# A change to a kernel

A Trainium2 kernel in raw Bass. Each change is traced through the code before it is run; then its result is given, and at the end why.

## The inputs

From the reference program:

~~~python
D_MODEL = 1024
BATCH = 1
SEQ = 512
DEPTH = 1
DEC_BATCH = 8
DEC_SEQ = 8
PAST_LEN = 4096
PAGE_SIZE = 128
GLA_HEADS = 4
GLA_DK = (D_MODEL // 2) // GLA_HEADS
GLA_DV = D_MODEL // GLA_HEADS
GLA_GATE_RANK = 16
GLA_TAU = 16.0
HGRN_EXPAND = 128
HGRN_HEADS = D_MODEL // HGRN_EXPAND
HGRN_DV = D_MODEL // HGRN_HEADS
LB_FLOOR = 1e-20
D_FF = ((8 * D_MODEL // 3 + 255) // 256) * 256
CHUNK = 64
EPS = 1e-6
SPLIT_SIZES = (
    GLA_HEADS * GLA_DK,
    GLA_HEADS * GLA_DK,
    GLA_HEADS * GLA_DV,
    GLA_HEADS * GLA_DV,
    GLA_GATE_RANK,
    HGRN_HEADS * HGRN_EXPAND,
    HGRN_HEADS * HGRN_EXPAND,
    HGRN_HEADS * HGRN_DV,
    HGRN_HEADS * HGRN_DV,
    D_MODEL,
    D_MODEL,
)
D_IN = sum(SPLIT_SIZES)
kernel_name = "gla_hgrn2_parallel_decoder_step"
_drawn_inputs = setup_inputs
def setup_inputs(seed: int = 0) -> dict:
    key = jax.random.key(seed)
    ks = jax.random.split(key, 16)
    f32 = jnp.float32
    nrm = lambda k, s, sc: jax.random.normal(k, s, f32) * sc
    gain = lambda k, s: 1.0 + 0.05 * jax.random.normal(k, s, f32)
    return {
        "x_prompt": nrm(ks[0], (BATCH, SEQ, D_MODEL), 1.0),
        "x_sample": nrm(ks[1], (DEC_BATCH, DEC_SEQ, D_MODEL), 1.0),
        "state_gla": nrm(ks[2], (DEPTH, DEC_BATCH, GLA_HEADS, GLA_DK, GLA_DV), 0.5),
        "state_hgrn": nrm(ks[3], (DEPTH, DEC_BATCH, HGRN_HEADS, HGRN_EXPAND, HGRN_DV), 0.5),
        "norm_mix_pre": gain(ks[4], (DEPTH, D_MODEL)),
        "norm_mix_post": gain(ks[5], (DEPTH, D_MODEL)),
        "norm_ffn_pre": gain(ks[6], (DEPTH, D_MODEL)),
        "norm_ffn_post": gain(ks[7], (DEPTH, D_MODEL)),
        "w_in": nrm(ks[8], (DEPTH, D_MODEL, D_IN), D_MODEL ** -0.5),
        "gla_w_lr2": nrm(ks[9], (DEPTH, GLA_GATE_RANK, GLA_HEADS * GLA_DK), GLA_GATE_RANK ** -0.5),
        "gla_b_lr": nrm(ks[10], (DEPTH, GLA_HEADS * GLA_DK), 0.1),
        "gla_onorm": gain(ks[11], (DEPTH, GLA_DV)),
        "hgrn_lb": nrm(ks[12], (DEPTH, HGRN_HEADS * HGRN_EXPAND), 0.5),
        "hgrn_onorm": gain(ks[13], (DEPTH, HGRN_DV)),
        "w_out": nrm(ks[14], (DEPTH, D_MODEL, D_MODEL), D_MODEL ** -0.5),
        "w_ffn_in": nrm(jax.random.fold_in(ks[15], 0), (DEPTH, D_MODEL, 2 * D_FF), D_MODEL ** -0.5),
        "w_ffn_out": nrm(jax.random.fold_in(ks[15], 1), (DEPTH, D_FF, D_MODEL), D_FF ** -0.5),
    }
def setup_inputs(seed=0):
    import zlib
    import numpy as np
    out = dict(_drawn_inputs(seed))
    spreads = {}
    factors = {}
    for name, (base, spread) in spreads.items():
        noise = np.random.default_rng([zlib.crc32(name.encode()), seed]).standard_normal(out[name].shape)
        drawn = base * np.exp(spread * noise) if base else spread * noise
        out[name] = __import__('jax').numpy.asarray(drawn.astype(out[name].dtype))
    for name, factor in factors.items():
        out[name] = (out[name] * factor).astype(out[name].dtype)
    return out
~~~

## The kernel

This version passes the check below. Parts that the changes do not touch are left out, as marked.

~~~python
from contextlib import ExitStack
import concourse.bass as bass
import concourse.mybir as mybir
ALU = mybir.AluOpType
ACT = mybir.ActivationFunctionType
F32 = mybir.dt.float32
F32R = mybir.dt.float32r
I32 = mybir.dt.int32
P = 128
D = 1024
KT = D // P
TP, NB, SL = 512, 8, 8
TS = NB * SL
T = TP + TS
HT = T // 2
C = 128
NC = TP // C
NT = NC + 1
# ... lines 19 to 25 left out
STRIP = 32
# ... lines 27 to 36 left out
NU = len(UNITS)
V0, GATE0 = 6, 10
V_ORDER = (0, 1, 4, 2, 3)
V_BANK = {0: 2, 1: 3, 4: 4, 2: 0, 3: 1}
UB = 1 + G * NU
UC = UB + D // P
HALF = D // 2
KPAIRS = FT // 2
# ... lines 45 to 48 left out
SET = ((6, 7, 2, 3), (0, 1, 4, 5))
F_BANK = {(0, 4): 6, (0, 0): 7, (0, 1): 2, (0, 2): 3, (0, 3): 0, (1, 4): 1, (1, 0): 4, (1, 1): 5, (1, 2): 6, (1, 3): 7}
PRODUCTS = {"p1": ("a11", "u0"), "p2": ("a12", "d0"), "p3": ("a11", "u1"), "p4": ("a12", "d1"),
            "p5": ("a21", "u0"), "p6": ("a22", "d0"), "p7": ("a21", "u1"), "p8": ("a22", "d1"),
            "m1": ("a11", "b11"), "m2": ("a12", "b21"), "m3": ("s4", "b22"), "m4": ("a22", "t4"),
# ... lines 54 to 60 stand in the diff
BANK = {"p1": 0, "p2": 0, "p3": 1, "p4": 1, "p5": 2, "p6": 2, "p7": 3, "p8": 3, "m1": 0, "m2": 0, "m5": 1, "m3": 1, "m6": 2, "m7": 3, "m4": 3}
STARTS = ("p1", "p3", "p5", "p7", "m1", "m5", "m6", "m7")
FIRST = {(0, "w0"): 1, (0, "w1"): 2, (1, "w1"): 3, (1, "w0"): 4}
GROUPS = ("g0", "g3", "g2", "g1")
GROUP_OF = {"u0": ("w0", 0), "d0": ("w0", 1), "u1": ("w1", 0), "d1": ("w1", 1), "b11": ("g0", 0), "b21": ("g0", 1), "t2": ("g3", 0), "t4": ("g3", 1), "b22": ("g1", 0), "t1": ("g2", 0), "t3": ("g2", 1)}
# ... lines 66 to 80 left out
NRAW, NSPL = 2, 3
# ... lines 82 to 91 left out
NO, PLACE, USES = {}, {}, [0, 0]
# ... lines 93 to 104 left out
def build(nc, x_prompt, x_sample, state_gla, state_hgrn, norm_mix_pre, norm_mix_post, norm_ffn_pre,
# ... lines 106 to 108 left out
    def sb(name, shape, dt=F32, on=None):
        return (on or keep).enter_context(nc.sbuf_tensor(name, shape, dt))
    def sem(name):
        return keep.enter_context(nc.semaphore(name))
    x_hi = sb("x_hi", [P, KT, T], F32R)
    x_lo = sb("x_lo", [P, KT, T], F32R)
    w_raw_t = sb("w_raw_t", [P, NRAW, KT, P])
    w_hi_t = sb("w_hi_t", [P, NSPL, KT, P], F32R)
    w_lo_t = sb("w_lo_t", [P, NSPL, KT, P], F32R)
    ident = sb("ident", [P, P])
    eps_c = sb("eps_c", [P, 1])
# ... lines 120 to 126 stand in the diff
    def out_bank(half, c):
        return ps[:, OUT_BANK[half][c], :]
    def slot(j, name):
        first = 4 + 2 * PLACE[j, name][0]
        return ps[:, first:first + 2, :].rearrange("p a b -> p (a b)")
# ... lines 132 to 180 left out
    m_hi = sem("m_hi")
    m_lo = sem("m_lo")
    v2 = lambda w: w.rearrange("o (k p) n -> p (o k) n", p=P)
    win_v, wout_v, wf1_v, wf2_v = v2(w_in), v2(w_out), v2(w_ffn_in), v2(w_ffn_out)
    xp_v = x_prompt.rearrange("o (c p) d -> c p (o d)", p=P)
    xs_v = x_sample.rearrange("b t d -> (b t) d")
    yp_v = y_prompt.rearrange("o (c p) d -> c p (o d)", p=P)
    ys_v = y_sample.rearrange("b t d -> (b t) d")
    tok = lambda c: P if c < NC else TS
# ... lines 190 to 192 left out
    def load_unit(eng, u, src, nk=KT):
        eng.dma_start(w_raw_t[:, u % NRAW, 0:nk, :], src).then_inc(w_raw[u % NRAW], 16)
    def rows(t):
        return t.rearrange("p k n -> p (k n)").rearrange("p (a n) -> p a n", a=2)
    def load_out(eng, u):
        half, kp = divmod(u - UB, KT // 2)
        eng.dma_start(rows(w_raw_t[:, u % NRAW, :, :]),
                      wout_v[:, 2 * kp:2 * kp + 2, half * HALF:(half + 1) * HALF]).then_inc(w_raw[u % NRAW], 16)
# ... lines 201 to 209 left out
    def split_hi(u, nk=KT):
        nc.scalar.activation(w_hi_t[:, u % NSPL, 0:nk, :], w_raw_t[:, u % NRAW, 0:nk, :],
                             ACT.Copy).then_inc(w_hi, 1)
    def split_lo(u, nk=KT):
        nc.vector.tensor_tensor(w_lo_t[:, u % NSPL, 0:nk, :], w_raw_t[:, u % NRAW, 0:nk, :],
                                w_hi_t[:, u % NSPL, 0:nk, :].bitcast(F32), ALU.subtract).then_inc(w_lo, 1)
    def unit_passes(u, out, hi, lo, nk=KT, first=True, last=True, ready=None):
        todo = [(w, x, k) for k in range(nk) for w, x in ((w_lo_t, hi), (w_hi_t, lo), (w_hi_t, hi))]
# ... lines 218 to 226 left out
    merged = sb("merged", [P, KT, T])
    sa = ExitStack()
    A = lambda name, shape, dt=F32: sb(name, shape, dt, sa)
# ... lines 230 to 235 left out
    E2_at = nc.sbuf_base
    E2 = A("E2", [P, 2, T])
    B = A("B", [P, 3, T])
    Z = A("Z", [P, 3, T])
    K_at = nc.sbuf_base
    K = A("K", [P, 3, T])
    glr = A("glr", [4 * GR, T])
    wlr4 = A("wlr4", [4 * GR, GH * P])
    mask = A("mask", [P, NL, C // 2])
    k_t_at = nc.sbuf_base
    k_t = A("k_t", [P, NT, 3 * P])
    v_t = A("v_t", [P, NT, 4 * P])
    sp_t = A("sp_t", [P, NC, 4 * P])
    ssg = h_t[:, 0:2, :].rearrange("p a (b v) -> p (a b) v", v=DVG)
    ssh = h_t[:, 2:4, :].rearrange("p a (b h v) -> p (a b) h v", h=2, v=P)
    blr4 = A("blr4", [P, GH])
    ones = A("ones", [P, P])
    ones_r = A("ones_r", [P, P], F32R)
    rowm = A("rowm", [P, 2 * NB])
    tick = A("tick", [1, 1])
# ... lines 256 to 262 stand in the diff
    for L in (2, 4, 8, 16, 32, 64, 128):
        blocks = (T if L <= SL else TP) // L
        over[L] = B[:, :, :].rearrange("p a b -> p (a b)")[:, at:at + 3 * blocks].rearrange("p (h n) -> p h n", h=3)
        at += 3 * blocks
    assert at <= 3 * T
    xt = [h_t[:, c, :] for c in range(NT)]
    gains = O[:, :, :].rearrange("p a b -> p (a b)")[:, 0:D].rearrange("p (k n) -> p k n", k=KT)
    gain_rows = ps[:, 6:8, :].rearrange("p a b -> p (a b)")
    glr_out = ps[:, 4:6, 0:HT]
    def turned_x(c):
# ... lines 273 to 279 stand in the diff
    def sqo(j, d):
        return E2[:, d, :] if d < 2 else norm_rows(j)[d - 2]
    def rs(j, h):
        return norm_rows(j)[(2, 0, 1)[h]]
    def rs_two(j):
        return Q[:, 0:2, :] if j == G - 1 else k_flat[:, 0:2 * T].rearrange("p (a t) -> p a t", a=2)
    def in_parts(j):
        return j < G - 1
    def square_part(j, h, hi):
        if h == 0:
            return E2_round[:, 1 if hi else 0, :]
        return K_round[:, h, :] if hi else k_t_round[:, h - 1, :]
    def summed(j):
        return 3 * (j + 1) if in_parts(j) else 3 * (G - 1) + 1
    def out_w(u, hi):
        if u - UB in (3, 4, 5, 7):
            return (xe_hi if hi else xe_lo)[:, {3: 0, 4: 1, 5: 2, 7: 0}[u - UB], 0:D].rearrange("p (a n) -> p a n", a=2)
        slot = (UB + 1 if u == UB + 6 else u) % NSPL
        return rows((w_hi_t if hi else w_lo_t)[:, slot, :, :])
    def out_hi(act, u):
        act.wait_ge(w_raw[u % NRAW], loaded(u))
        act.activation(out_w(u, True), rows(w_raw_t[:, u % NRAW, :, :]), ACT.Copy).then_inc(w_hi, 1)
    def out_lo(dve, u):
        dve.wait_ge(w_hi, u + 1)
        dve.tensor_tensor(out_w(u, False), rows(w_raw_t[:, u % NRAW, :, :]), out_w(u, True).bitcast(F32), ALU.subtract).then_inc(w_lo, 1)
# ... lines 305 to 314 stand in the diff
        n, w = (2, DVG) if i < 2 else (4, P)
        return [(4 * g + (2 * i if i < 2 else 0) + a, 512 * g + a * w) for a in range(n) for g in range(2)]
    def ss_rows(i, b):
        first = TS * (i % 2) + 32 * (b // 4)
        return slice(first, first + 32)
    def second(ap, L):
        return ap.rearrange("p (n b) -> p n b", b=2 * L)[:, :, L:2 * L]
    E2_round = nc.alloc_sbuf_tensor_at("E2_round", [P, 2, T], F32R, offset=E2_at)
    K_round = nc.alloc_sbuf_tensor_at("K_round", [P, 3, T], F32R, offset=K_at)
    k_t_round = nc.alloc_sbuf_tensor_at("k_t_round", [P, 3, T], F32R, offset=k_t_at)
    sa.close()
    a32 = sb("a32", [P, FT, T])
    xe_hi = sb("xe_hi", [P, 3, 2 * T], F32R)
    xe_lo = sb("xe_lo", [P, 3, 2 * T], F32R)
    w2_hi = sb("w2_hi", [P, 12, P], F32R)
    w2_lo = sb("w2_lo", [P, 12, P], F32R)
    work = sb("work", [P, 5 * T])
# ... lines 332 to 334 left out
    part = sb("part", [P, 2, NT])
# ... lines 336 to 338 left out
    def _(sp):
        sp.dma_start(gain[:, 0, :], norm_mix_pre).then_inc(gain_in, 16)
        for c in range(NT):
            sp.dma_start(xt[c][0:tok(c), :], xp_v[c] if c < NC else xs_v).then_inc(x_in[c], 16)
        load_unit(sp, 0, win_v[:, :, GLR:GLR + P])
        load_unit(sp, 1, win_v[:, :, UNITS[0][0]:UNITS[0][0] + P])
        for t, v in ((gain[:, 1, :], hgrn_lb),
                     (onm[:, 0:2], gla_onorm), (onm[:, 2:3], hgrn_onorm), (blr4[:, :], gla_b_lr),
                     *((wlr4[i * GR:(i + 1) * GR, :], gla_w_lr2.rearrange("o r d -> (o r) d")) for i in range(4))):
            sp.dma_start(t, v).then_inc(small, 16)
        for j in range(G):
            for n, (col, width, t) in enumerate(UNITS):
# ... lines 351 to 353 left out
                sp.wait_ge(w_lo, u)
                if col == "v":
                    load_values(sp, u, j, t)
                else:
                    first = j * width + col + t * P
                    load_unit(sp, u, win_v[:, :, first:first + P])
        for u in range(UB, UB + 5):
            sp.wait_ge(w_lo, u)
            load_out(sp, u)
    @block.gpsimd
    def _(pool):
        n = 0
        for t in (ident, ones, mask, rowm):
            ins = nc.gpsimd.memset(t[:], 0.0 if t is ident else 1.0)
            ins.then_inc(consts, 1)
# ... lines 369 to 378 left out
        nc.gpsimd.tensor_tensor(w_hi_t[:, 0, :, GR:2 * GR], w_raw_t[:, 0, :, 0:GR], w_hi_t[:, 0, :, 0:GR].bitcast(F32),
                                ALU.subtract).then_inc(low_s, 1)
# ... lines 381 to 385 left out
        nc.gpsimd.tensor_tensor(w_lo_t[:, 1, :, :], w_raw_t[:, 1, :, :], w_hi_t[:, 1, :, :].bitcast(F32), ALU.subtract).then_inc(w_lo, 1)
# ... lines 387 to 404 left out
        nc.gpsimd.tensor_tensor(rowm[:, 0:NB], rowm[:, 0:NB], rowm[:, NB:2 * NB], ALU.add).then_inc(consts, 1)
# ... lines 406 to 415 left out
        def store_states(j):
# ... lines 417 to 424 left out
            if in_parts(j):
                pool.wait_ge(sq_hi, j + 1)
                for h in (1, 2):
                    nc.gpsimd.tensor_tensor(square_part(j, h, False), norm_rows(j)[h - 1], square_part(j, h, True).bitcast(F32),
                                            ALU.subtract).then_inc(sq_lo, 1)
# ... lines 430 to 432 left out
        def add_squares(j):
            pool.wait_ge(o_sq, j * 4 + 2)
            nc.gpsimd.tensor_tensor(E2[:, 0, :], E2[:, 0, :], E2[:, 1, :], ALU.add).then_inc(sq_sum, 1)
            if in_parts(j):
# ... lines 437 to 439 left out
                nc.gpsimd.tensor_tensor(square_part(j, 0, False), E2[:, 0, :], square_part(j, 0, True).bitcast(F32),
                                        ALU.subtract).then_inc(sq_sum, 1)
        load_states(0)
        pool.wait_ge(x_hi_s, NT)
        nc.gpsimd.tensor_copy(x_both[:, :, 0:TS], x_hi[:, :, TP:T].bitcast(F32)).then_inc(both_s, 1)
        pool.wait_ge(x_lo_s, NT)
        nc.gpsimd.tensor_copy(x_both[:, :, TS:P], x_lo[:, :, TP:T].bitcast(F32)).then_inc(both_s, 1)
# ... lines 447 to 452 left out
    def _(act):
        act.preload_act_table_set("natural_log_exp_and_others")
        act.wait_ge(setup, SETUP)
        for i in range(NT + 2):
            if i < NT:
# ... lines 458 to 463 left out
                act.activation(stat[0:n, 1, i:i + 1], stat[0:n, 1, i:i + 1], ACT.Exp, scale=-0.5).then_inc(squared, 1)
            if i >= 2:
                c = i - 2
                act.wait_ge(turned, c + 1)
                act.activation(x_hi[:, :, tokens(c)], turned_x(c), ACT.Copy).then_inc(x_hi_s, 1)
# ... lines 469 to 477 left out
        act.activation(halves(glr[:, :]), glr_out[0:4 * GR], ACT.Copy).then_inc(unit_free, 1)
# ... lines 479 to 481 left out
        def freed(ins, j, name):
            ins.then_inc(step_free[PLACE[j, name][0]], 1)
        def evacuate(j, n):
            src = proj(j * NU + n + 1)
            act.wait_ge(unit_done, j * NU + n + 2)
            if n < 2:
                act.activation(halves(Z[:, 1 + n, :]), src, ACT.Copy).then_inc(unit_free, 1)
            elif n == 2:
                act.activation(halves(K[:, 0, :]), src, ACT.Copy).then_inc(unit_free, 1)
# ... lines 491 to 493 left out
            elif n % 2 == 0:
                act.wait_ge(gate_s, j * 4 + (n - GATE0) // 2 + 1)
                act.activation(halves(E2[:, 0, :]), src, ACT.Sigmoid).then_inc(unit_free, 1)
            else:
                act.activation(halves(E2[:, 1, :]), src, ACT.Sigmoid)
                act.activation(halves(Gt[:, (n - GATE0) // 2, :]), src, ACT.Copy).then_inc(unit_free, 1)
                act.drain().then_inc(gate_in, 1)
        def spread(h):
            for b in range(NB):
                ins = act.activation(kblk[h][:, b, :], k_t[:, NC, h * P:(h + 1) * P], ACT.Copy, scale=rowm[:, b:b + 1])
            ins.then_inc(kblk_s, 1)
        def values(j, i):
# ... lines 506 to 510 left out
            if c < NC:
                ins = act.activation(v_t[:, c, :], ps[:, V_BANK[c], :], ACT.Copy)
                if i == 1:
                    ins.then_inc(unit_free, 3)
                if i == NT - 1:
                    ins.then_inc(unit_free, 1)
            else:
                act.activation(v_swap_t[0:TS, :], ps[TS:P, V_BANK[c], :], ACT.Copy)
                act.activation(v_swap_t[TS:P, :], ps[0:TS, V_BANK[c], :], ACT.Copy).then_inc(v_swap, 1)
        def output(j, d):
            freed(act.activation(O[:, d, :], step(j, f"o{d}")[:, 0:T], ACT.Copy), j, f"o{d}")
        def squares(j, d0):
# ... lines 523 to 526 left out
            if d0 == 2 and in_parts(j):
                for h in (1, 2):
                    ins = act.activation(square_part(j, h, True), norm_rows(j)[h - 1], ACT.Copy)
                ins.then_inc(sq_hi, 1)
        def norm(j, heads):
            for h in heads:
                s = step(j, f"norm{h}")
                freed(act.activation(halves(rs(j, h)), s.rearrange("p (a b) -> p a b", a=2)[:, :, 0:HT], ACT.Ln, scale=1.0 / (DVG if h == 0 else P), bias=eps_c[:, :]), j, f"norm{h}")
# ... lines 535 to 537 left out
        def decays(j):
            s = step(j, "decay")
            freed(act.activation(halves(Z[:, 0, :]), s.rearrange("p (a b) -> p a b", a=2)[:, :, 0:HT],
                                 ACT.Identity, bias=blr4[:, j:j + 1]), j, "decay")
            act.drain()
            act.activation(T3[:, :, :], Z[:, :, :], ACT.Abs)
            act.drain()
            act.activation(T3[:, :, :], T3[:, :, :], ACT.Exp, scale=-1.0)
# ... lines 546 to 552 stand in the diff
            for h in range(2):
                act.activation(Z[:, 1 + h, :], B[:, 1 + h, :], ACT.Exp, bias=lb[:, 5, 2 * j + h:2 * j + h + 1])
                act.activation(K[:, 1 + h, :], K[:, 1 + h, :], ACT.Exp, bias=lb[:, 5, 2 * j + h:2 * j + h + 1])
            act.drain().then_inc(l2_act, 1)
        def turn_k(j):
            freed(act.activation(k_flat[:, 0:8 * P], step(j, "kt0"), ACT.Copy), j, "kt0")
            s = step(j, "kt1")
            act.activation(k_flat[:, 8 * P:12 * P], s[:, 0:4 * P], ACT.Copy)
            act.activation(k_flat[0:TS, 12 * P:14 * P], s[0:TS, 4 * P:6 * P], ACT.Copy)
            freed(act.activation(k_flat[TS:2 * TS, 12 * P:14 * P].rearrange("p (a d) -> p a d", a=2),
                                 s[0:TS, 4 * P:8 * P].rearrange("p (a d) -> p a d", d=2 * P)[:, :, 0:P], ACT.Copy), j, "kt1")
# ... lines 564 to 636 left out
        for k in range(KT - 2, KT):
            act.wait_ge(merged_s, G + 1 + k - (KT - 2))
            early_hi(k)
    @block.vector
    def _(dve):
        dve.memset(eps_c[:, :], EPS)
        dve.memset(one_c[:, :], 1.0)
        dve.memset(stat[:, :, :], 1.0).then_inc(setup, 1)
# ... lines 645 to 651 left out
        dve.tensor_tensor(gains, ident[:, :].rearrange("p (o n) -> p o n", o=1).broadcast_to([P, KT, P]),
                          gain[:, 0, :].rearrange("p (k o) -> p k o", o=1).broadcast_to([P, KT, P]), ALU.mult).then_inc(gain_diag, 1)
        dve.wait_ge(gain_row, 1)
        for i in range(NT + 2):
            if i < NT:
                n = tok(i)
                dve.wait_ge(squared, i + 1)
                dve.scalar_tensor_tensor(xt[i][0:n, :], xt[i][0:n, :], stat[0:n, 1, i:i + 1], gain_rows[0:n, :],
                                         ALU.mult, ALU.mult).then_inc(scaled, 1)
            if i >= 2:
                c = i - 2
                dve.wait_ge(x_hi_s, c + 1)
                dve.tensor_tensor(x_lo[:, :, tokens(c)], turned_x(c), x_hi[:, :, tokens(c)].bitcast(F32), ALU.subtract).then_inc(x_lo_s, 1)
# ... lines 665 to 667 left out
        dve.tensor_tensor(lb[:, 1, :], gain[:, 1, :], gain[:, 1, :], ALU.subtract).then_inc(lb_d, 1)
# ... lines 669 to 682 left out
        def freed(ins, j, name):
            ins.then_inc(step_free[PLACE[j, name][0]], 1)
# ... lines 685 to 688 left out
        def log_decays(j):
# ... lines 690 to 694 left out
            dve.tensor_tensor(K[:, 1:3, :], B[:, 1:3, :], Z[:, 1:3, :], ALU.subtract).then_inc(l_dve, 1)
        def block_decays(j):
# ... lines 697 to 706 left out
            dve.tensor_copy(dec[:, :, NC:NC + NB], over[SL][:, :, TP // SL:T // SL]).then_inc(dec_s, 1)
        def level_next(j, i):
            step(j, f"level{i}")
            L = LEVELS[i]
            q, k = blocks_of(Q, 2 * L), blocks_of(K, 2 * L)
            if 2 * L > SL:
# ... lines 713 to 716 left out
                first, behind = two[:, :, :, 0:1], two[:, :, :, 1:2]
            else:
# ... lines 719 to 721 left out
                first, behind = two[:, :, 0:1], two[:, :, 1:2]
            dve.tensor_tensor(qf, qf, first.broadcast_to(shape), ALU.mult)
            ins = dve.tensor_tensor(kf, kf, behind.broadcast_to(shape), ALU.mult)
            ins.then_inc(lvl if i < NL - 1 else qs, 1)
        def level_take(j, i):
# ... lines 727 to 729 left out
            L = LEVELS[i]
            n = C // 2 // L
            if L >= 32:
                for t in range(0, C, 2 * L):
                    for up in (0, 1):
                        ins = dve.tensor_copy(Am[t:t + L, up:3 * NC:2, t + L:t + 2 * L],
# ... lines 736 to 739 left out
            ins = dve.copy_predicated(
# ... lines 741 to 743 left out
            if L <= 4:
                n = TS // 2 // L
                o = 3 * NC * C // 2
                ins = dve.copy_predicated(
# ... lines 748 to 751 left out
        def diagonal(j):
            s = step(j, "diag")
            one = ident[:, :].bitcast(I32).rearrange("p (o t) -> p o t", o=1)
            for t in range(0, C, STRIP):
# ... lines 756 to 759 left out
                ins = dve.copy_predicated(Am[strip, :, strip], one[strip, :, strip].broadcast_to([STRIP, 3 * NC, STRIP]), got[:, 0:3 * NC, :])
            freed(ins, j, "diag")
        def gate(j, t):
# ... lines 763 to 765 left out
            dve.scalar_tensor_tensor(Gt[:, t, :], Gt[:, t, :], onm[:, min(t, 2):min(t, 2) + 1], E2[:, 0, :],
                                     ALU.mult, ALU.mult).then_inc(gate_s, 1)
        def states(j):
            dve.wait_ge(st_in, j * 48 + 48)
            dve.memset(tick[:, :], 0.0)
            for i in range(2):
                dve.drain()
                s = step(j, f"ds{i}")
                for c in (2 * i, 2 * i + 1):
                    dS = s[:, (c % 2) * 4 * P:(c % 2 + 1) * 4 * P]
                    if c == 0:
                        ins = dve.tensor_copy(sp_t[:, 0, :], dS)
                    else:
                        if c != 2:
                            dve.drain()
                        for h, (a, b) in enumerate(((0, 256), (256, 384), (384, 512))):
                            ins = dve.scalar_tensor_tensor(sp_t[:, c, a:b], sp_t[:, c - 1, a:b], dec[:, h, c:c + 1],
                                                           dS[:, a:b], ALU.mult, ALU.add)
                freed(ins, j, f"ds{i}")
                dve.drain().then_inc(sp_s, 1)
        def sample_states(j, i):
# ... lines 787 to 789 left out
            for b, o in state_places(i):
                st = ssg[:, b, :] if h == 0 else ssh[:, b, h - 1, :]
                ins = dve.scalar_tensor_tensor(st, st, dec[:, h, NC + b:NC + b + 1],
                                               s[:, o:o + w], ALU.mult, ALU.add)
            freed(ins, j, f"ss{i}")
# ... lines 795 to 801 stand in the diff
            dve.drain()
        for j, n in SLOTS:
            if j < G:
                if 8 <= n < 8 + NL:
                    level_next(j, n - 8)
                dve.wait_ge(w_hi, j * NU + n + 4)
                split_lo(j * NU + n + 3)
                if n == GATE0:
                    dve.wait_ge(v_swap, j + 1)
                    freed(dve.tensor_tensor(v_t[:, NC, :], ps[:, V_BANK[NC], :], v_swap_t, ALU.add), j, "v")
                if n == 4:
                    log_decays(j)
                if n == 6:
                    block_decays(j)
                if n == 7:
                    if j == 0:
                        dve.wait_ge(consts, CONSTS)
                    diagonal(j)
                    dve.tensor_tensor(Q[:, :, :], Q[:, :, :], Z[:, :, :], ALU.mult).then_inc(lvl, 1)
# ... lines 821 to 828 left out
            if 0 < j < G:
# ... lines 830 to 841 left out
                if n == 5:
# ... lines 843 to 845 left out
                    dve.tensor_tensor(merged[:, 2 * j - 2:2 * j, :], O[:, 0:2, :], O[:, 2:4, :], ALU.add).then_inc(merged_s, 1)
# ... lines 847 to 864 left out
        for i in range(2):
# ... lines 866 to 869 left out
            dve.tensor_tensor(merged[:, KT - 2 + i, :], O[:, i, :], O[:, 2 + i, :], ALU.add).then_inc(merged_s, 1)
        early_lo(KT - 1)
    @block.tensor
    def _(pe):
# ... lines 874 to 896 left out
        def do_step(j, name):
# ... lines 898 to 904 left out
            elif name == "diag":
                pe.wait_ge(qk_in, j + 1)
                for a in range(3 * NT):
                    c, h = divmod(a, 3)
                    for t in range(0, tok(c), STRIP):
                        cols = slice(c * C + t, c * C + t + STRIP)
                        m = nc.tensor.matmul(s[t:t + STRIP, a * STRIP:(a + 1) * STRIP], K[:, h, cols], Q[:, h, cols], start=True, stop=True)
            elif name[:5] == "level":
                i = int(name[5:])
                L = LEVELS[i]
# ... lines 915 to 948 left out
            elif name[0] == "o":
                d = int(name[1:])
                h = head_of[d]
                cols = slice(d * P, (d + 1) * P)
# ... lines 953 to 969 left out
            elif name[:4] == "norm":
# ... lines 971 to 980 left out
                for q in range(2):
                    half = slice(q * HT, (q + 1) * HT)
# ... lines 983 to 1002 left out
        def value_unit(j, q):
# ... lines 1004 to 1008 left out
            hi, lo = (rows(t[:, u % NSPL, :, :]) for t in (w_hi_t, w_lo_t))
            for i, c in enumerate(V_ORDER):
# ... lines 1011 to 1015 left out
                todo = []
# ... lines 1017 to 1027 left out
        for j, n in SLOTS:
# ... lines 1029 to 1035 left out
            elif n < 3:
                pe.wait_ge(unit_free, UB)
                pe.wait_ge(m_lo, 2 * n + 2)
                pe.wait_ge(w_lo, UB + n + 2)
                for c in range(NC):
                    for kk in range(2):
                        out_part(nc.tensor, UB + n, c, kk, n == 0 and kk == 0, kk == 1)
            for h, name in slot_steps(j, n):
                do_step(h, name)
    a32_flat = a32[:, :, :].rearrange("p k n -> p (k n)")
    merged_flat = merged[:, :, :].rearrange("p k n -> p (k n)")
    def place(row, n, first=0):
# ... lines 1048 to 1053 stand in the diff
    quarter = lambda ap: ap.rearrange("p (k n) -> p k n", k=KT // 2)
    sums = {"s1": quarter(place(4, 2 * T, 2 * D)), "s2": quarter(place(12, 2 * T)), "s3": quarter(place(0, 2 * T)),
            "s4": quarter(place(2, 2 * T))}
    x_raw = {"a11": mt[:, 0:4, 0:HT], "a12": mt[:, 4:8, 0:HT], "a21": mt[:, 0:4, HT:T], "a22": mt[:, 4:8, HT:T]}
    def operand(name, hi):
        at = X_PLACE[name]
        if at < 4:
            return (x_hi if hi else x_lo)[:, 2 * at:2 * at + 2, :].rearrange("p a n -> p (a n)").rearrange("p (k n) -> p k n", k=4)
        return quarter((xe_hi if hi else xe_lo)[:, at - 4, :])
    raw_even = merged_flat[:, 0:2 * D].rearrange("p (u k n) -> p u k n", u=2, k=KT)
    w_sums = merged_flat[:, 2 * D:4 * D].rearrange("p (s k n) -> p s k n", s=4, k=4)
    def raw_pair(i):
        return w_raw_t[:, :, :, :] if i % 2 == 1 else raw_even
    def ring(slot, hi):
        if slot < NSPL:
            return (w_hi_t if hi else w_lo_t)[:, slot, :, :]
        return (w2_hi if hi else w2_lo)[:, 0:KT, :]
    def group(i, g, hi):
        if g == "g1":
            return (w2_hi if hi else w2_lo)[:, KT:KT + 4, :]
        return ring(GSLOT[i, g], hi)
    def group_raw(i, g):
# ... lines 1076 to 1081 left out
        first = 0 if g == "g2" else 2
        return w_sums[:, first:first + 2, :, :].rearrange("p s k n -> p (s k) n")
    def group_no(i, g):
        return 4 * (i - PLAIN) + GROUPS.index(g) + 1
    def bank(i, m):
        return ps[:, SET[i % 2][BANK[m]], 0:HT]
# ... lines 1088 to 1091 left out
        before = mine[mine.index((i, g)) - 1]
        return max(PRODUCT_NO[before[0], m] for m, (x, b) in PRODUCTS.items() if GROUP_OF[b][0] == before[1] and (before[0], m) in PRODUCT_NO) + 1
    def low_parts(eng, i, g):
        if (i, g) in FIRST:
            eng.wait_ge(first_lo, FIRST[i, g])
# ... lines 1097 to 1108 stand in the diff
    h_s = sem("h_s")
    h_rms = sem("h_rms")
    hn_s = sem("hn_s")
    h_turn = sem("h_turn")
    x_tok = sem("x_tok")
# ... lines 1114 to 1163 left out
    def turned_tile(c):
        b = TURN_BANK[c]
        return ps[:, b:b + 2, :].rearrange("p a b -> p (a b)").rearrange("p (k t) -> p k t", k=KT)[:, :, 0:tok(c)]
    def f_bank(half, t):
        return ps[:, F_BANK[half, t], :]
    XM = TP - HT
    @block.sync
    def _(sp):
        def load_pair(i, u, first):
            sp.dma_start(raw_pair(i)[:, u, :, :], wf1_v[:, :, first:first + P]).then_inc(pair_raw[i % 2], 16)
        def load_rows(n):
            half, kp = divmod(n, KPAIRS)
            sp.dma_start(rows(w_raw_t[:, n % NRAW, :, :]),
                         wf2_v[:, 2 * kp:2 * kp + 2, half * HALF:(half + 1) * HALF]).then_inc(d_raw[n % NRAW], 16)
        sp.wait_ge(m_lo, KT // 2)
        load_pair(0, 0, 0)
        load_pair(0, 1, FF)
        for u in range(UB + 5, UC):
            sp.wait_ge(w_lo, u)
            load_out(sp, u)
            if u == UB + 5:
                sp.wait_ge(step_done, NO[G - 1, "o3"] + 1)
# ... lines 1186 to 1192 stand in the diff
        load_pair(1, 1, FF + P)
        sp.wait_ge(w_lo, UC + 1)
        load_pair(1, 0, P)
        for i in range(2, FT):
            if i < PLAIN + 2:
                sp.wait_ge(first_lo, 2 * (i - 1))
            else:
                low_parts(sp, i - 2, "g1")
            load_pair(i, 0, i * P)
            load_pair(i, 1, FF + i * P)
        low_parts(sp, FT - 2, "g1")
        sp.dma_start(g_last, norm_ffn_post.partition_broadcast(P).rearrange("p o d -> p (o d)")).then_inc(g_in, 16)
        low_parts(sp, FT - 1, "g1")
        load_rows(0)
        load_rows(1)
        for n in range(2, ND):
            sp.wait_ge(d_lo, n - 1)
            load_rows(n)
        for i, t in enumerate(ORDER):
            n = tok(t)
            out = yp_v[t] if t < NC else ys_v
            sp.wait_ge(y_front, i + 1)
            sp.dma_start(out[:, 0:HALF], f_half[0:n, t, :]).then_inc(y_out, 16)
            sp.wait_ge(y_back, i + 1)
            sp.dma_start(out[:, HALF:D], f_back[t][0:n, :]).then_inc(y_out, 16)
        sp.wait_ge(y_out, 2 * 16 * NT)
# ... lines 1219 to 1226 left out
    def _(act):
# ... lines 1228 to 1230 left out
        act.wait_ge(pair_raw[0], 32)
        for g in ("w0", "w1"):
            act.activation(group(0, g, True), group_raw(0, g), ACT.Copy).then_inc(plain_hi, 1)
        act.wait_ge(out_done, NT)
        out_hi(act, UB + 7)
# ... lines 1236 to 1242 stand in the diff
            act.activation(stat[0:n, 1, c:c + 1], src, ACT.Ln, scale=1.0 / D, bias=bias)
            act.drain()
            act.activation(stat[0:n, 1, c:c + 1], stat[0:n, 1, c:c + 1], ACT.Exp, scale=-0.5).then_inc(done, 1)
        for c in range(NT):
            n = tok(c)
            out_square(0, c)
            act.activation(stat[0:n, 0, c:c + 1], part[0:n, 0, c:c + 1], ACT.Identity, scale=1.0 / D, bias=eps_c[0:n, :])
        act.drain()
        def h_square(c):
            n = tok(c)
            act.wait_ge(h_s, c + 1)
            act.activation(msq[0:n, :], h_t[0:n, c, :], ACT.Square, accum_out=stat[0:n, 0, c:c + 1])
            act.drain()
            root(c, stat[0:n, 0, c:c + 1], eps_c[0:n, :], h_rms)
        def x_copy(c):
            act.wait_ge(h_turn, c + 1)
            act.activation(mt[:, :, c * P:c * P + tok(c)], turned_tile(c), ACT.Copy).then_inc(x_tok, 1)
        def first_x_hi(x):
            act.drain()
            act.activation(operand(x, True), x_raw[x], ACT.Copy).then_inc(a_hi, 1)
        def front(i):
# ... lines 1264 to 1266 left out
            act.activation(fa[:, i % 2, HT:T], bank(i, "m1"), ACT.Copy).then_inc(m1_s, 1)
        def corner(i):
            act.wait_ge(product, PRODUCT_NO[i, "m2"] + 1)
            act.activation(fa[:, i % 2, 0:HT], bank(i, "m2"), ACT.Copy).then_inc(c11_s, 1)
        def sum_hi(k, x):
            act.wait_ge(s_rest, k)
            act.activation(operand(x, True), sums[x], ACT.Copy).then_inc(xs_hi, 1)
        def group_hi(i, g):
# ... lines 1275 to 1280 left out
            act.activation(group(i, g, True), group_raw(i, g), ACT.Copy).then_inc(g_hi, 1)
# ... lines 1282 to 1316 left out
        for x in ("a21", "a22"):
            act.activation(operand(x, True), x_raw[x], ACT.Copy).then_inc(xs_hi, 1)
# ... lines 1319 to 1337 left out
        def rows_hi(n):
# ... lines 1339 to 1343 left out
            act.activation(d_ring(n, True), w_raw_t[:, n % NRAW, :, :], ACT.Copy).then_inc(d_hi, 1)
        def act_hi(n):
# ... lines 1346 to 1349 left out
            for kk in range(2):
# ... lines 1351 to 1353 left out
                act.activation(act_tile(n, kk)[:, 0:T], a32[:, k, :], ACT.Copy).then_inc(k_hi, 1)
# ... lines 1355 to 1366 left out
        def squares(half):
            for i, t in enumerate(ORDER):
                n = tok(t)
                src = f_bank(half, t)
                if t < NC and not (half == 0 and t == NC - 1):
                    act.wait_ge(f_done, 4 * half + i + 1)
                elif t < NC:
                    act.wait_ge(d_done, KPAIRS)
                else:
                    act.wait_ge(f_done, 4 * half + 1)
                    act.activation(f_two[0:TS, 1, :], src[TS:2 * TS, :], ACT.Copy).then_inc(s_lo, 1)
                    act.wait_ge(s_sum, half + 1)
                    src = f_half[:, t, :] if half == 0 else f_two[:, 0, :]
                act.activation(junk[half][0:n, t, :], src[0:n, :], ACT.Square, accum_out=part[0:n, half, t:t + 1]).then_inc(sq_s, 1)
# ... lines 1381 to 1383 left out
                else:
                    act.activation(stat[0:n, 1, t:t + 1], part[0:n, 1, t:t + 1], ACT.Ln, scale=1.0 / D, bias=stat[0:n, 0, t:t + 1])
                    act.drain()
                    act.activation(stat[0:n, 1, t:t + 1], stat[0:n, 1, t:t + 1], ACT.Exp, scale=-0.5).then_inc(y_rms, 1)
# ... lines 1388 to 1395 left out
    def _(dve):
        def group_lo(i, g):
# ... lines 1398 to 1401 left out
            dve.tensor_tensor(group(i, g, False), group_raw(i, g), group(i, g, True).bitcast(F32),
                              ALU.subtract).then_inc(first_lo if (i, g) in FIRST else g_lo, 1)
        def weight_sums(i, parts=(0, 1, 2)):
            q = raw_pair(i).rearrange("p u (s k) n -> p (u s) k n", s=2)
            if 0 in parts:
                dve.wait_ge(pair_raw[i % 2], 32 * (i // 2 + 1))
                dve.tensor_tensor(w_sums[:, 0:2, :, :], q[:, 2:4, :, :], q[:, 0:3:2, :, :], ALU.subtract).then_inc(t_s, 1)
                dve.drain()
            if 1 in parts:
                dve.tensor_tensor(w_sums[:, 2, :, :], q[:, 3, :, :], w_sums[:, 0, :, :], ALU.subtract).then_inc(t_s, 1)
                dve.drain()
                dve.tensor_tensor(w_sums[:, 3, :, :], q[:, 1, :, :], w_sums[:, 2, :, :], ALU.subtract).then_inc(t_s, 1)
        def operand_lo(x):
            src = x_raw[x] if x in x_raw else sums[x]
            dve.tensor_tensor(operand(x, False), src, operand(x, True).bitcast(F32), ALU.subtract).then_inc(xs_lo, 1)
        out_lo(dve, UB + 6)
        group_lo(0, "w0")
# ... lines 1419 to 1427 stand in the diff
            dve.scalar_tensor_tensor(hn[0:n, c % 3, :], h_t[0:n, c, :], stat[0:n, 1, c:c + 1], g_pre[0:n, :],
                                     ALU.mult, ALU.mult).then_inc(hn_s, 1)
        dve.wait_ge(g_post_in, 16)
        dve.wait_ge(st_out, 80 * G)
        def first_half_gain(c):
            half_gain(0, c, m_half0[0:tok(c), c, :], m_zero)
        for c in range(NT):
            first_half_gain(c)
        def second_sum(c):
            n = tok(c)
            return hn[0:n, c % 3, HALF:D]
        def new_h(c):
            n, back = tok(c), second_sum(c)
            if c >= 3:
                dve.wait_ge(h_turn, c - 2)
            half_gain(1, c, back, m_half)
# ... lines 1444 to 1452 stand in the diff
        main, rest, whole = slice(0, XM), slice(XM, HT), slice(0, HT)
        new_h(0)
        new_h(1)
        dve.wait_ge(g_pre_in, 16)
        normed(0)
# ... lines 1458 to 1479 left out
        x_sum("s2", sums["s1"], ALU.subtract, x_raw["a11"], rest).then_inc(s_rest, 1)
# ... lines 1481 to 1483 left out
        x_sum("s3", x_raw["a11"], ALU.subtract, x_raw["a21"], whole).then_inc(s_rest, 1)
# ... lines 1485 to 1487 left out
        dve.tensor_tensor(sums["s4"], x_raw["a12"], sums["s2"], ALU.subtract).then_inc(s_rest, 1)
# ... lines 1489 to 1494 left out
        def gated(i):
            dve.wait_ge(sig_s, i + 1)
            dve.drain()
            dve.tensor_tensor(a32[:, i, :], fs, fu[:, i % 2, :], ALU.mult).then_inc(act_s, 1)
        def plain_gated(i):
# ... lines 1500 to 1502 left out
            dve.tensor_tensor(a32[:, i, 0:HT], fs[:, 0:HT], bank(i, "p3"), ALU.mult)
            dve.tensor_tensor(a32[:, i, HT:T], fs[:, HT:T], bank(i, "p7"), ALU.mult).then_inc(act_s, 1)
# ... lines 1505 to 1518 left out
        def rows_lo(n):
            dve.wait_ge(d_hi, n + 1)
            dve.tensor_tensor(d_ring(n, False), w_raw_t[:, n % NRAW, :, :], d_ring(n, True).bitcast(F32), ALU.subtract).then_inc(d_lo, 1)
        def act_lo(n):
            for kk in range(2):
                k, t = 2 * (n % KPAIRS) + kk, act_tile(n, kk)
                dve.wait_ge(k_hi, 2 * n + kk + 1)
                dve.tensor_tensor(t[:, T + TS:2 * T], a32[:, k, 0:TP], t[:, 0:TP].bitcast(F32), ALU.subtract).then_inc(k_lo, 1)
                dve.tensor_tensor(t[:, T:T + TS], a32[:, k, TP:T], t[:, TP:T].bitcast(F32), ALU.subtract).then_inc(k_lo, 1)
# ... lines 1528 to 1563 left out
        def first_half():
            for i, t in enumerate(ORDER):
                n = tok(t)
                if t == NC:
                    dve.wait_ge(s_lo, 1)
                    dve.tensor_tensor(f_half[0:n, t, :], f_bank(0, t)[0:n, :], f_two[0:n, 1, :], ALU.add).then_inc(s_sum, 1)
                    dve.wait_ge(sq_s, 1)
                    dve.tensor_tensor(f_half[0:n, t, :], f_half[0:n, t, :], g_last[0:n, 0:HALF], ALU.mult).then_inc(f_free, 1)
                else:
                    dve.wait_ge(sq_s, i + 1)
                    dve.tensor_tensor(f_half[:, t, :], f_bank(0, t), g_last[:, 0:HALF], ALU.mult).then_inc(f_free, 1)
        def second_half():
            for i, t in enumerate(ORDER):
                n = tok(t)
                if t == NC:
                    dve.wait_ge(s_lo, 2)
                    dve.tensor_tensor(f_two[0:n, 0, :], f_bank(1, t)[0:n, :], f_two[0:n, 1, :], ALU.add).then_inc(s_sum, 1)
                dve.wait_ge(sq_s, NT + i + 1)
                src = f_bank(1, t) if t < NC else f_two[:, 0, :]
                dve.tensor_tensor(f_back[t][0:n, :], src[0:n, :], g_last[0:n, HALF:D], ALU.mult)
                dve.wait_ge(y_rms, i + 1)
                dve.scalar_tensor_tensor(f_half[0:n, t, :], f_half[0:n, t, :], stat[0:n, 1, t:t + 1], h_t[0:n, t, 0:HALF],
                                         ALU.mult, ALU.add).then_inc(y_front, 1)
                dve.drain()
                dve.scalar_tensor_tensor(f_back[t][0:n, :], f_back[t][0:n, :], stat[0:n, 1, t:t + 1], h_t[0:n, t, HALF:D],
                                         ALU.mult, ALU.add).then_inc(y_back, 1)
# ... lines 1590 to 1598 left out
    def _(pe):
        def turn(c):
# ... lines 1601 to 1604 left out
            for k in range(KT):
                ins = nc.tensor.transpose(turned_tile(c)[:, k, :], hn[0:n, c % 3, k * P:(k + 1) * P], ident[0:n, 0:n])
            ins.then_inc(h_turn, 1)
        pe.wait_ge(step_free[0], USES[0] + 1)
        for kp in range(3):
            for kk in range(2):
                ins = out_part(nc.tensor, UB + kp, NC, kk, kp == 0 and kk == 0, kk == 1)
            ins.then_inc(unit_done, 1)
# ... lines 1613 to 1617 left out
        for kk in range(2):
            pe.wait_ge(m_lo, KT - 1 + kk)
            for c in range(NT):
                ins = out_part(nc.tensor, UB + 3, c, kk, False, kk == 1)
                if kk == 1:
                    ins.then_inc(out_done, 1)
# ... lines 1624 to 1629 left out
        for c in range(NT):
            if c >= 3:
                pe.wait_ge(m_zero, c - 2)
            for u in ((UB + 7,) if c < 2 else (UB + 4, UB + 6, UB + 5, UB + 7)):
                for kk in range(2):
                    ins = out_part(nc.tensor, u, c, kk, u == UB + 4 and kk == 0, kk == 1)
                if c == NC and u < UB + 7:
                    ins.then_inc(x_free, 1)
            ins.then_inc(out_done, 1)
# ... lines 1639 to 1642 left out
        def do_product(i, m):
# ... lines 1644 to 1649 left out
            if m in STARTS and i < 2:
# ... lines 1651 to 1654 left out
                if i == 1:
                    pe.wait_ge(m_half, NC if m == "p1" else NT)
# ... lines 1657 to 1664 left out
            for k in range(4):
                for n, (w, xx) in enumerate(((w_l, x_h), (w_h, x_l), (w_h, x_h))):
                    ins = nc.tensor.matmul(bank(i, m), w[:, k0 + k, :], xx[:, k, :], start=(k == 0 and n == 0 and m in STARTS),
                                           stop=(k == 3 and n == 2), skip_group_check=True)
            ins.then_inc(product, 1)
        for i, m in PAIR_ORDER:
# ... lines 1671 to 1677 stand in the diff
            hi, lo = rows(d_ring(n, True)), rows(d_ring(n, False))
            todo = []
            for kk in kks:
                x = act_tile(n, kk)
                if t < NC:
                    x_h, x_l = x[:, t * P:(t + 1) * P], x[:, T + TS + t * P:T + TS + (t + 1) * P]
                    todo += [(x_h, lo[:, kk, :]), (x_l, hi[:, kk, :]), (x_h, hi[:, kk, :])]
                else:
                    both = x[:, TP:T + TS]
                    todo += [(both, lo[:, kk, :]), (both, hi[:, kk, :])]
            for i, (x, w) in enumerate(todo):
                m = nc.tensor.matmul(f_bank(half, t), x, w, start=first and i == 0, stop=last and i == len(todo) - 1)
# ... lines 1690 to 1745 left out
~~~

## The check

Each version is built for the chip and then run in the instruction-level simulator with its race detector on. The run must end, and the outputs must be finite and agree with the reference within bounds. A version can fail by a data race, a semaphore race, a deadlock, NaN or inf, wrong values, a read of memory that it has not written, or a refusal by the build. The simulator fills memory that was never written with NaN and refuses most reads of bytes that still belong to an earlier tile. The race detector takes semaphore waits and drains, with what follows from them, as order. Queue order serves between TensorE's matmuls and transposes, except in the row-tile case below; on another engine it does not order a compute instruction's write after an earlier compute instruction's read, whatever the distance. It also counts as data races, when nothing orders them, two engines on one PSUM bank and 32-partition quadrant, reads included; two matmuls from different row tiles of one tiling mode into one bank and quadrant; and two Pool instructions in which different Q7 cores both read or both write the same 16 partitions, the cores being counted from each operand's start partition. A wait on an engine's compute instruction covers its earlier compute instructions. Most reads of SBUF or PSUM bytes last written under another tensor's name are refused, padding included.

## Change 1, to the kernel above

~~~diff
--- before.py
+++ after.py
@@ -54,7 +54,7 @@
             "m5": ("s1", "t1"), "m6": ("s2", "t2"), "m7": ("s3", "t3")}
 TURN = ("m1", "m6", "m7", "m5", "m2", "m4", "m3")
 PLAIN = 2
-PAIR_ORDER = ([(0, "p1"), (0, "p3"), (0, "p2"), (1, "p1"), (0, "p4"), (1, "p3"), (1, "p2"), (1, "p4")]
+PAIR_ORDER = ([(0, "p1"), (0, "p3"), (0, "p2"), (0, "p4"), (1, "p3"), (1, "p4"), (1, "p1"), (1, "p2")]
               + [(0, m) for m in ("p5", "p6", "p7", "p8")] + [(1, m) for m in ("p5", "p7", "p6", "p8")]
               + [(i, m) for i in range(PLAIN, FT) for m in TURN])
 PRODUCT_NO = {im: r for r, im in enumerate(PAIR_ORDER)}
@@ -120,7 +120,9 @@
     one_c = sb("one_c", [P, 1])
     gain = sb("gain", [P, 2, KT])
     stat = sb("stat", [P, 2, NT])
+    h_at = nc.sbuf_base
     h_t = sb("h_t", [P, NT, D])
+    x_both = nc.alloc_sbuf_tensor_at("x_both", [P, KT, P], F32R, offset=h_at + 4 * NC * D)
     ps = keep.enter_context(nc.psum_tensor("ps", [P, 8, 512], F32))
     def proj(u):
         return ps[:, 2 * (u % 2):2 * (u % 2) + 2, 0:HT]
@@ -256,7 +258,7 @@
     onm = A("onm", [P, 3])
     lb = A("lb", [P, 6, HH])
     dec = A("dec", [P, 3, NC + NB])
-    x_both = A("x_both", [P, KT, P], F32R)
+    v_swap_t = A("v_swap_t", [P, 4 * P])
     k_flat = k_t[:, :, :].rearrange("p a b -> p (a b)")
     kblk = [t[:, :, :].rearrange("p a b -> p (a b)")[:, 0:NB * P].rearrange("p (b d) -> p b d", b=NB) for t in (T3, B)]
     over, at = {1: Z[:, :, :]}, 0
@@ -273,7 +275,6 @@
         return ps[:, 2 * (c % 3):2 * (c % 3) + 2, :].rearrange("p a b -> p (a b)").rearrange("p (k t) -> p k t", k=KT)[:, :, 0:tok(c)]
     def tokens(c):
         return slice(c * P, c * P + tok(c))
-    v_swap_t = h_t[:, NC, 0:4 * P]
     square = v_t[:, :, :].rearrange("p a b -> p (a b)")[:, 0:D]
     def norm_rows(j):
         return [Q[:, i, :] for i in range(3)] if j == G - 1 else [k_flat[:, i * T:(i + 1) * T] for i in range(3)]
@@ -305,10 +306,11 @@
     def out_part(pe, u, c, kk, first, last):
         half, kp = divmod(u - UB, KT // 2)
         k = 2 * kp + kk
-        cols = slice(c * P, (c + 1) * P) if c < NC else slice(T - P, T)
+        cols = slice(c * P, (c + 1) * P) if c < NC else slice(0, P)
         hi, lo = out_w(u, True), out_w(u, False)
-        for i, (x, w) in enumerate(((x_hi, lo), (x_lo, hi), (x_hi, hi))):
-            ins = pe.matmul(out_bank(half, c), x[:, k, cols], w[:, kk, :], start=first and i == 0, stop=last and i == 2, skip_group_check=True)
+        todo = ((x_hi, lo), (x_lo, hi), (x_hi, hi)) if c < NC else ((x_both, lo), (x_both, hi))
+        for i, (x, w) in enumerate(todo):
+            ins = pe.matmul(out_bank(half, c), x[:, k, cols], w[:, kk, :], start=first and i == 0, stop=last and i == len(todo) - 1, skip_group_check=True)
         return ins
     head_of = (0, 0, 1, 2)
     def state_places(i):
@@ -546,7 +548,8 @@
             act.drain()
             act.activation(T3[:, :, :], T3[:, :, :], ACT.Ln, bias=one_c[:, :]).then_inc(z_abs, 1)
         def early_hi(k):
-            act.activation(x_hi[:, k, :], merged[:, k, :], ACT.Copy).then_inc(m_hi, 1)
+            act.activation(x_hi[:, k, 0:TP], merged[:, k, 0:TP], ACT.Copy)
+            act.activation(x_both[:, k, 0:TS], merged[:, k, TP:T], ACT.Copy).then_inc(m_hi, 1)
         def keys(j):
             act.wait_ge(l_dve, j + 1)
             act.activation(Z[:, 0, :], B[:, 0, :], ACT.Exp, scale=1.0 / TAU)
@@ -795,7 +798,8 @@
             dve.drain().then_inc(ss_s, 1)
         def early_lo(k):
             dve.wait_ge(m_hi, k + 1)
-            dve.tensor_tensor(x_lo[:, k, :], merged[:, k, :], x_hi[:, k, :].bitcast(F32), ALU.subtract).then_inc(m_lo, 1)
+            dve.tensor_tensor(x_lo[:, k, 0:TP], merged[:, k, 0:TP], x_hi[:, k, 0:TP].bitcast(F32), ALU.subtract)
+            dve.tensor_tensor(x_both[:, k, TS:P], merged[:, k, TP:T], x_both[:, k, 0:TS].bitcast(F32), ALU.subtract).then_inc(m_lo, 1)
         def gated(j, d):
             dve.wait_ge(o_sq, j * 4 + d + 2)
             dve.tensor_tensor(O[:, d:d + 2, :], O[:, d:d + 2, :], Gt[:, d:d + 2, :], ALU.mult)
@@ -1048,6 +1052,7 @@
         return a32_flat[:, row * T + first:row * T + first + n]
     g_post = place(0, D)
     g_pre = place(2, D)
+    xs_keep = place(12, D)
     hn = place(4, 3 * D).rearrange("p (s d) -> p s d", s=3)
     msq = place(10, D)
     mt = a32[:, FT - KT:FT, :]
@@ -1097,12 +1102,16 @@
         else:
             eng.wait_ge(g_lo, group_no(i, g))
     m_half0 = work[:, 0:NT * HALF].rearrange("p (t n) -> p t n", t=NT)
+    low_rows = hn[0:TS, NC % 3, 0:HALF]
+    m_sample = (m_half0[0:TS, NC, :], hn[0:TS, NC % 3, HALF:D])
     h_in = [sem(f"h_in{c}") for c in range(NT)]
     g_post_in = sem("g_post_in")
     g_pre_in = sem("g_pre_in")
     out_done = sem("out_done")
     m_sq = sem("m_sq")
     m_zero = sem("m_zero")
+    m_low = sem("m_low")
+    m_sum = sem("m_sum")
     first_lo = sem("first_lo")
     m_rms = sem("m_rms")
     m_half = sem("m_half")
@@ -1186,7 +1195,7 @@
                 sp.dma_start(g_post, norm_mix_post.partition_broadcast(P).rearrange("p o d -> p (o d)")).then_inc(g_post_in, 16)
         sp.wait_ge(st_out, 80 * G)
         for c in range(NT):
-            sp.dma_start(h_t[0:tok(c), c, :], xp_v[c] if c < NC else xs_v).then_inc(h_in[c], 16)
+            sp.dma_start(h_t[:, c, :] if c < NC else xs_keep[0:TS, :], xp_v[c] if c < NC else xs_v).then_inc(h_in[c], 16)
         sp.wait_ge(merged_s, G + 2)
         sp.dma_start(g_pre, norm_ffn_pre.partition_broadcast(P).rearrange("p o d -> p (o d)")).then_inc(g_pre_in, 16)
         sp.wait_ge(w_lo, UC)
@@ -1236,7 +1245,12 @@
         def out_square(half, c):
             n = tok(c)
             act.wait_ge(out_done, NT * half + c + 1)
-            act.activation(msq[0:n, 0:HALF], out_bank(half, c)[P - n:P, :], ACT.Square, accum_out=part[0:n, half, c:c + 1]).then_inc(m_sq, 1)
+            src = out_bank(half, c)
+            if c == NC:
+                act.activation(low_rows, src[TS:2 * TS, :], ACT.Copy).then_inc(m_low, 1)
+                act.wait_ge(m_sum, half + 1)
+                src = m_sample[half]
+            act.activation(msq[0:n, 0:HALF], src, ACT.Square, accum_out=part[0:n, half, c:c + 1]).then_inc(m_sq, 1)
             act.drain()
         def root(c, src, bias, done):
             n = tok(c)
@@ -1419,9 +1433,13 @@
         group_lo(0, "w1")
         out_lo(dve, UB + 7)
         def half_gain(half, c, out, done):
-            n = tok(c)
+            n, src = tok(c), out_bank(half, c)
+            if c == NC:
+                dve.wait_ge(m_low, half + 1)
+                dve.tensor_tensor(m_sample[half], src[0:TS, :], low_rows, ALU.add).then_inc(m_sum, 1)
+                src = m_sample[half]
             dve.wait_ge(m_sq, NT * half + c + 1)
-            dve.tensor_tensor(out, out_bank(half, c)[P - n:P, :], g_post[P - n:P, half * HALF:(half + 1) * HALF], ALU.mult).then_inc(done, 1)
+            dve.tensor_tensor(out, src, g_post[0:n, half * HALF:(half + 1) * HALF], ALU.mult).then_inc(done, 1)
         def normed(c):
             n = tok(c)
             dve.wait_ge(h_rms, c + 1)
@@ -1444,9 +1462,10 @@
             dve.wait_ge(h_in[c], 16)
             dve.drain()
             dve.wait_ge(m_rms, c + 1)
-            dve.scalar_tensor_tensor(h_t[0:n, c, 0:HALF], m_half0[0:n, c, :], stat[0:n, 1, c:c + 1], h_t[0:n, c, 0:HALF],
+            old = h_t[:, c, :] if c < NC else xs_keep[0:TS, :]
+            dve.scalar_tensor_tensor(h_t[0:n, c, 0:HALF], m_half0[0:n, c, :], stat[0:n, 1, c:c + 1], old[:, 0:HALF],
                                      ALU.mult, ALU.add)
-            dve.scalar_tensor_tensor(h_t[0:n, c, HALF:D], back, stat[0:n, 1, c:c + 1], h_t[0:n, c, HALF:D],
+            dve.scalar_tensor_tensor(h_t[0:n, c, HALF:D], back, stat[0:n, 1, c:c + 1], old[:, HALF:D],
                                      ALU.mult, ALU.add).then_inc(h_s, 1)
         def x_sum(x, a, op, b, cols):
             return dve.tensor_tensor(sums[x][:, :, cols], a[:, :, cols], b[:, :, cols], op)
@@ -1671,7 +1690,7 @@
             do_product(i, m)
             if (i, m) == (0, "p1"):
                 turn(3)
-            if (i, m) == (1, "p1"):
+            if (i, m) == (1, "p4"):
                 turn(NC)
         def tile(n, t, kks, first, last):
             half = n // KPAIRS
~~~

### Trace

1. Hunks in order.
   - `PAIR_ORDER`: pair 0 finishes p1 to p4, then (1,p3), (1,p4), (1,p1), (1,p2). Banks 6, 7 and 0, 1; semaphores `first_lo`, `m_half`, `product`.
   - `x_both` moves onto chunk 4 of `h_t`.
   - `v_swap_t` becomes its own A tensor (2048 B replaces 4096 B); its alias in `h_t` goes.
   - `out_part`: the sample chunk uses `x_both`, two passes.
   - `early_hi`/`early_lo`: sample columns go to `x_both`.
   - `xs_keep` (rows 12 to 13.78 of `a32`), `low_rows` and `m_sample` (in `hn` slot 1, `m_half0` chunk 4), `m_low`, `m_sum`.
   - The SP load of the sample residual goes to `xs_keep`.
   - `out_square`, `half_gain`: sum of the two PSUM halves; `new_h`: the sample residual is read from `xs_keep`.
   - `turn(NC)` moves from after (1,p1) to after (1,p4).

2. Does the new order make a cycle? `turn(NC)` used to follow (1,"p1"), whose u0 is in group w0, and `FIRST[(1,"w0")]` is 4. Now it follows (1,p3) and (1,p4), both group w1, with `FIRST[(1,"w1")]` = 3. Less is needed from `group_lo` than before. Operands are a11 and a12 in both orders, since (0,p2) already stood ahead of the turn. (1,p3) asks `m_half` >= 5 where (1,p1) asked 4; the fifth comes from `new_h(4)`, which of the turns waits only for `h_turn` >= 2. `turn(NC)` needs the normalised chunk 4, later than `new_h(4)` anyway. SP already loads `load_pair(1, 1, ...)` before `load_pair(1, 0, ...)`, so w1 comes first there too. No new cycle.

3. Do start flags and banks survive? Pair 0 uses 6 (p1, p2) and 7 (p3, p4); pair 1 uses 0 and 1. Each start precedes its accumulate: p1 before p2, p3 before p4, in both pairs. (1,p1) comes after (1,p3), so bank 0 is covered by the stronger `m_half` wait. `TURN_BANK` is left out. `PRODUCT_NO` is recomputed from the list, so consumers' counts follow.

4. Do `x_both`'s bytes clash with `h_t`? Offset is 4·4·1024 = 16384 B into `h_t`, length 8·128·4 = 4096 B, exactly chunk 4. `ssg` and `ssh` use chunks 0 to 3, and `v_swap_t` has left. `xt[4]` is last read by the transposes; ACT's `x_hi` copy waits `turned`, and Pool waits `x_hi_s` >= 5 before its first copy and `x_lo_s` >= 5 before the second. Pool writes columns 0:64 and 64:128 under the name `x_both`, so no read meets the old name.

5. `early_hi` overwrites `x_both` while a value unit may still read it? The wait before the early calls is left out. The old code overwrote `x_hi` row k at that point, read by every unit including those after the values (V0 = 6, gates from 10). Matmuls complete in program order per the Trainium skill's TensorE page, so a wait that releases `x_hi` from the last unit releases `x_both` as well.

6. Is the product complete? For c = 4 the stationary columns 0:64 are hi and 64:128 lo. Rows 0:64 get hi·w_lo + hi·w_hi, rows 64:128 get lo·w_lo + lo·w_hi. Their sum is all four terms. `m_hi` sits on the second activation and covers the first; `m_lo` sits on the second subtract. `early_lo` reads `x_both[:, k, 0:TS]` after `m_hi` >= k+1. `last` now falls at i == 1 for c = 4, by `len(todo) - 1`.

7. PSUM reads and the new semaphores, half 0. ACT: `out_done` >= 5, copy rows 64:128 to `low_rows`, `m_low` = 1, wait `m_sum` >= 1. DVE runs chunks 0 to 3 on `m_sq`, then waits `m_low` >= 1, adds, `m_sum` = 1. ACT squares `m_sample[0]`, `m_sq` = 5, DVE multiplies in place. No cycle, and ACT and DVE never read the bank together. The add has one PSUM input and one SBUF input, both starting at partition 0: legal. The PE's next use of that bank, in `turn(1)`, waits `hn_s` >= 2, which follows the add.

8. Is `low_rows` free at that first copy? It is 13312 to 15360 B of the A region, old tensors hidden. `out_done` >= 5 stands behind `m_lo` = 8, hence the last merge on DVE and the last `early_hi` on ACT. The exported states are in `h_t` and `sp_t`, the latter behind `E2`, B, Z and K. Closed.

9. Half 1: ACT writes `low_rows` in `hn` slot 1, which chunk 1 also uses. DVE is safe: `new_h(4)` waits `h_turn` >= 2. ACT's copy itself waits only `out_done` >= 10, and the printed lines do not show that this implies `turn(1)`. It is ordered if `x_copy(1)` (`h_turn` >= 2) stands before `out_square(1, NC)` on ACT; those call lines are left out. Likewise the wait on `m_sum` >= 2 needs `h_square(1)` ahead of it on ACT, also left out. An open risk, with no printed line showing it fails.

10. `xs_keep` is 27648 to 31744 B of `a32`. The SP load follows `step_done` of the last o3, `st_out` >= 80·G and `w_lo` >= UB+7. PE's `pe.wait_ge(w_lo, UB + n + 2)` for unit UB+n shows unit u counts as u+2, so that last wait covers `out_lo(UB+5)`. It does not visibly cover the last merges, as `g_pre` keeps its own `merged_s` wait. Which A tensor lies at 27648 B depends on lines left out before `E2`. A tensor such as T3 would be free there; Q or O might not be. Undecided.

11. Later users of those bytes: `s2` is `place(12, 2 * T)`, overlapping `xs_keep`. `new_h(4)` ends with `h_s`, then `h_rms` = 5, and `normed(4)` waits it on DVE, which orders the read before later writes. Columns `rest` of `s2` need chunk 4 turned, so they come after. The placing of the `main` columns is left out, but they need tokens of `turn(3)`, after (0,p1).

12. `new_h(4)` writes `h_t` chunk 4 over `x_both`: it waits `m_sq` >= 10, which follows `out_done` >= 10, so the PE's reads are finished. It reads `old` from `xs_keep` after `h_in[4]`, rows 0:64, written under `a32`. `normed(4)` rewrites rows 0:64 of slot 1 after the `h_rms` wait, so the earlier reads of `low_rows` and `m_sample[1]` are ordered.

13. Weighing: arithmetic, names, PSUM sharing and product order close. The riskiest accesses are ACT's half-1 write of `low_rows` and the DMA into `xs_keep`; the half-1 add is closed on DVE by `dve.wait_ge(h_turn, c - 2)`, while ACT's side rests on lines left out. If it fails, a data race is likeliest, a deadlock on `m_sum` next. No printed line shows a fault, so the forecast is a pass with moderate confidence.

Verdict before the run: it passes the check (chance of passing: 62 in 100).

### Result

The version was refused by the build.

~~~text
AssertionError: SBUF tensor x_both_49 offset=103208 not aligned to 32
  line 1762, in kernel: build(nc, *args)
  line 125, in build: x_both = nc.alloc_sbuf_tensor_at("x_both", [P, KT, P], F32R, offset=h_at + 4 * NC * D)
~~~

## Trying a fix

The build refuses `x_both` at offset 103208. The change passes `offset=h_at + 4 * NC * D`, and 4·4·1024 is 16384, so `h_at` was 86824, 8 past a multiple of 32. It is `nc.sbuf_base` at the raw end of `stat`, 40 bytes long. With starts rounded to 32 after `ident`, `stat` runs from 128 to 168, and 168 mod 32 is 8. So `h_t` likely starts above `h_at`. The repair can anchor the alias to `h_t` itself; counting back from its end does so whatever the rounding. A second slip of the change: `v_swap_t` was a slice of `h_t`, an access pattern, and is now a bare tensor handle, passed whole to the `tensor_tensor` that fills `v_t[:, NC, :]`. That operand must be sliced; the other printed uses already are.

~~~diff
--- before.py
+++ after.py
@@ -121,7 +121,6 @@
     gain = sb("gain", [P, 2, KT])
     stat = sb("stat", [P, 2, NT])
-    h_at = nc.sbuf_base
     h_t = sb("h_t", [P, NT, D])
-    x_both = nc.alloc_sbuf_tensor_at("x_both", [P, KT, P], F32R, offset=h_at + 4 * NC * D)
+    x_both = nc.alloc_sbuf_tensor_at("x_both", [P, KT, P], F32R, offset=nc.sbuf_base - 4 * D)
     ps = keep.enter_context(nc.psum_tensor("ps", [P, 8, 512], F32))
     def proj(u):
@@ -813,5 +812,5 @@
                 if n == GATE0:
                     dve.wait_ge(v_swap, j + 1)
-                    freed(dve.tensor_tensor(v_t[:, NC, :], ps[:, V_BANK[NC], :], v_swap_t, ALU.add), j, "v")
+                    freed(dve.tensor_tensor(v_t[:, NC, :], ps[:, V_BANK[NC], :], v_swap_t[:, :], ALU.add), j, "v")
                 if n == 4:
                     log_decays(j)
~~~

The base after `h_t` is its end, so subtracting 4096 bytes gives the start of chunk 4, on a multiple of 32 if `h_t` starts on one. Slicing `v_swap_t` restores an access pattern of the same shape. Space and counts are unchanged. The accesses of steps 9 and 10 have not run yet: the load of `xs_keep` before the `merged_s` wait and ACT's second write of `low_rows` may still race. Chance of passing: 64 in 100.

The patched version passed the check.

The run confirms that counting back from the end of `h_t` gives an offset the build accepts, and that the rest of the change passes; the patched version was not run on a chip. The patch cures the fault and gives up no part of the change. "That operand must be sliced" is not proven: no run tested that edit alone. The accesses of steps 9 and 10, named as possible races, raised no report.

## Why change 1 failed

The deciding rule comes from the message: a tensor placed at an explicit offset must start on a multiple of its alignment, here 32 bytes. Before the change `x_both` was an ordinary `A` tensor, so the allocator chose its start. `K_at` and `k_t_at` use the same idiom, and the printed tensors from `E2` up to them have sizes that are multiples of 32; what stands ahead of `E2_at` is left out.

On a chip. The build refuses this version, so no program exists and nothing reaches a chip.

The trace in hindsight. Step 4 went wrong: "Offset is 4·4·1024 = 16384 B into `h_t`, length 8·128·4 = 4096 B, exactly chunk 4." It took `nc.sbuf_base` for the start of `h_t` and checked only the distance from it. `h_t` is 20480 bytes long, a multiple of 32, so the patched offset, counted back from its end, is aligned only if `h_t` starts on a multiple of 32; it therefore did not start at 86824. `stat` just above, and the 4-byte `eps_c` and `one_c`, should have raised both alignment and whether the cursor equals the next tensor's start. Step 13's claim that names close inherits this. Its sentence "No printed line shows a fault" was false too: the lines of `stat`, `h_at` and `x_both` are printed.

Step 8 ended "Closed" although, as step 10 says of the same region, the tensors before `E2` are not printed; the word went further than its evidence, though the patched version makes the same access and passed. The risks left open in steps 9 and 10 stand unchanged in the patched version, so under the check they were not faults.

No step visited `v_swap_t` as an operand. The change turned it from a slice into a whole tensor and still passed it bare to `tensor_tensor`. The patched version slices it; no run shown tests the bare form by itself.

To carry over. When a change places a tensor at an offset taken from `nc.sbuf_base`, check the bytes of the tensor just before it modulo 32 (here 40 leaves the 8 that was seen), and whether the cursor really is where the next tensor will start.
